# A change to a kernel

A Trainium2 kernel in raw Bass. Each change is traced through the code before it is run; then its result is given, and at the end why.

## The inputs

From the reference program:

~~~python
D_MODEL = 1024
BATCH = 1
SEQ = 256
DEPTH = 2
GDN_HEADS = 4
GDN_DK = 128
GDN_DV = 128
CONV_WIDTH = 4
GDN_CHUNK = 64
ATT_HEADS = 4
ATT_DH = 128
IDX_HEADS = 4
IDX_DH = 64
TOPK_MAX = 256
Q_BLOCK = 128
GLA_HEADS = 4
GLA_DK = D_MODEL // 2 // GLA_HEADS
GLA_DV = D_MODEL // GLA_HEADS
GLA_RANK = 16
GLA_TAU = 16.0
GLA_CHUNK = 64
N_GROUPS = 4
EXPERTS_PER_GROUP = 8
N_EXPERTS = N_GROUPS * EXPERTS_PER_GROUP
TOP_K_EXPERTS = 2
D_EXPERT = 512
MOE_BLOCK = 128
ROPE_THETA = 10000.0
EPS = 1e-6
GDN_QK = GDN_HEADS * GDN_DK
GDN_V = GDN_HEADS * GDN_DV
ATT_W = ATT_HEADS * ATT_DH
EVEN_SPLITS = [GDN_QK, GDN_QK, GDN_V, GDN_V, GDN_HEADS, GDN_HEADS,
               ATT_W, ATT_W, ATT_W, IDX_HEADS * IDX_DH, IDX_DH, IDX_HEADS]
EVEN_IN = int(sum(EVEN_SPLITS))
EVEN_MIX = GDN_V + ATT_W
ODD_SPLITS = [GLA_HEADS * GLA_DK, GLA_HEADS * GLA_DK, GLA_HEADS * GLA_DV,
              GLA_HEADS * GLA_DV, GLA_RANK]
ODD_IN = int(sum(ODD_SPLITS))
ODD_MIX = GLA_HEADS * GLA_DV
def setup_inputs(seed=0):
    out = dict(first_inputs(seed))
    for name, value in second_inputs(seed + 1).items():
        if name != "x":
            out[name + "_2"] = value
    return out
def setup_inputs(seed=0):
    import zlib
    import numpy as np
    out = dict(_drawn_inputs(seed))
    spreads = {}
    factors = {'norm_mix': 2.814,
     'gdn_dt_bias': 8.0,
     'gdn_out_norm': 6.363,
     'gla_b_gate2': 3.718,
     'gla_out_norm': 8.0,
     'router_group_b': 8.0,
     'router_exp_b': 5.638,
     'b_gate_2': 8.0,
     'b_forget_2': 64.0,
     'mla_q_norm_2': 8.0,
     'mla_kv_norm_2': 8.0,
     'conv_b_2': 5.904,
     'conv_ln_g_2': 7.117,
     'conv_ln_b_2': 8.0,
     'b_router_group_2': 8.0,
     'b_router_expert_2': 7.271}
    for name, (base, spread) in spreads.items():
        noise = np.random.default_rng([zlib.crc32(name.encode()), seed]).standard_normal(out[name].shape)
        drawn = base * np.exp(spread * noise) if base else spread * noise
        out[name] = jnp.asarray(drawn.astype(out[name].dtype))
    for name, factor in factors.items():
        out[name] = (out[name] * factor).astype(out[name].dtype)
    return out
~~~

## The kernel

This version passes the check below. Parts that the changes do not touch are left out, as marked.

~~~python
from contextlib import ExitStack
import concourse.bass as bass
import concourse.mybir as mybir
import numpy as np
ALU = mybir.AluOpType
ACT = mybir.ActivationFunctionType
F32 = mybir.dt.float32
I32 = mybir.dt.int32
U32 = mybir.dt.uint32
AX = mybir.AxisListType
P = 128
D = 1024
KD = D // P
S = 256
NT = S // P
H = 4
CH = 64
# ... lines 18 to 31 left out
MIX2 = dict(cq=0, ckv=256, kr=384, sbq=416, sbv=928, conv=1184, fxq=1696, fxv=2208, ff=2464, gate=2468)
def constant_columns():
# ... lines 34 to 39 left out
    def rotation(half, heads, width, first=0):
# ... lines 41 to 53 left out
    half = np.zeros((P, 2, CH))
# ... lines 55 to 118 left out
class Engine:
# ... lines 120 to 125 left out
    def skip(self, name, n=1):
        base, k = self.seen.setdefault(name, (0, 0))
        self.seen[name] = (base, k + n)
    def due(self, name, n=1):
        if self.loops:
            assert name in self.loops[-1][0] or n == 0, f"{name} in a loop"
        self.skip(name, n)
        return self.value(name)
# ... lines 134 to 157 left out
router_ready route_pre route_exp route_done tokens_turned tokens_ready ranks_ready place_ready
# ... lines 159 to 165 stand in the diff
    ctx = ExitStack()
    with ctx:
        slab_words = NR * SLOT + vec_w + 2 * KD * S + 2 * S + 18450
        slab = ctx.enter_context(nc.sbuf_tensor("slab", [P, slab_words], F32))
        psum = ctx.enter_context(nc.psum_tensor("psum", [P, 8, 512], F32))
        sems = {n: ctx.enter_context(nc.semaphore(n)) for n in SIGNALS}
# ... lines 172 to 174 left out
        for s in range(NR):
            sems[f"slot{s}"] = ctx.enter_context(nc.semaphore(f"slot{s}"))
        def view(at, *dims):
            n = int(np.prod(dims))
            assert 0 <= at and at + n <= slab_words, (at, dims, slab_words)
            v = slab[:, at:at + n]
            if len(dims) == 2:
                v = v.rearrange("p (a b) -> p a b", a=dims[0])
            if len(dims) == 3:
                v = v.rearrange("p (a b c) -> p a b c", a=dims[0], b=dims[1])
            return v
        ring = view(0, NR, SLOT)
        VEC = NR * SLOT
        vec = view(VEC, vec_w)
        XO = VEC + vec_w
        xT = view(XO, KD, S)
        HO = XO + KD * S
        hT = view(HO, KD, S)
        cosM, sinM = view(HO + KD * S, S), view(HO + KD * S + S, S)
        AO = HO + KD * S + 2 * S
        AEND = slab_words
        def v(name, *dims):
            at, n = vec_at[name]
            return view(VEC + at, *(dims or (n,)))
        ident, ones = v("ident"), v("ones")
        small = v("small")
        EPS6, EPS5, ONE, LQ, ZERO = (small[:, j:j + 1] for j in range(5))
        def banks(b, n, *dims):
            r = psum[:, b:b + n, :].rearrange("p a b -> p (a b)")
            m = int(np.prod(dims))
            r = r[:, 0:m]
            if len(dims) == 2:
                r = r.rearrange("p (a b) -> p a b", a=dims[0])
            if len(dims) == 3:
                r = r.rearrange("p (a b c) -> p a b c", a=dims[0], b=dims[1])
            return r
        def over(ap, *dims):
            return ap.unsqueeze(1).broadcast_to([ap.shape[0], *dims, ap.shape[-1]])
        def along(ap, n):
            return ap.unsqueeze(len(ap.shape)).broadcast_to([*ap.shape, n])
        mm = nc.tensor.matmul
        V, A, G = nc.vector, nc.scalar, nc.gpsimd
# ... lines 217 to 219 left out
        def sl(s, k, at=0, n=None):
            w = SLOT // k
            return ring[:, s, :].rearrange("p (k n) -> p k n", k=k)[:, :, at:at + (n or w)]
        def fill_cols(w, c0, n, extra=()):
            def f(s):
                r = [(sl(s, KD, 0, n), kxn(w, c0, n))]
                at = n
                for c, m in extra:
                    r.append((sl(s, KD, at, m), kxn(w, c, m)))
                    at += m
                return r
            return f
        def ada_fills(l):
            return [fill_cols(a["ada_w"][l], 512 * j, 512) for j in range(12)]
        def out_fills(w):
            return [fill_cols(w, 512 * j, 512) for j in range(2)]
# ... lines 236 to 261 left out
        def mix2_fills(l):
            w = a["w_in_2"][l]
            def ukv(s):
# ... lines 265 to 267 left out
            def gate(dc):
                def f(s):
                    return [(sl(s, KD)[:, :, 128 * n:128 * n + 128], kxn(w, MIX2["gate"] + n * D + dc * P, P))
                            for n in range(4)]
                return f
            def branch(j):
                def f(s):
# ... lines 275 to 284 stand in the diff
        GLA_FREE = [1, 3, 5, 7, 9, 11, 13, 15, 17]
        GLA_UNITS = 17
        MOE1_FREE = [1, 1, 2, 2, 3, 3]
# ... lines 288 to 297 stand in the diff
                s = at[0] % NR
                if at[2][s] is not None:
                    sp.wait_ge(sems["unit_done"], at[2][s])
                for dst, src in f(s):
                    sp.dma_start(dst, src).then_inc(sems[f"slot{s}"], 16)
# ... lines 303 to 308 left out
            def experts(l, kind, pass_fills, free):
# ... lines 310 to 312 left out
                with sp.Fori(1, passes) as i:
                    for j, f in enumerate(pass_fills(l, i)):
                        s = (at[0] + j) % NR
                        sp.wait_ge(sems["unit_done"], (i - 1) * units + (first + free[j]))
                        for dst, src in f(s):
                            sp.dma_start(dst, src).then_inc(sems[f"slot{s}"], 16)
# ... lines 319 to 331 left out
            sp.wait_ge(sems["x_ready"], 7)
            sp.dma_start(out.rearrange("(k p) n -> p k n", p=P), xT).then_inc(sems["stored"], 16)
            sp.wait_ge(sems["stored"], 16)
# ... lines 335 to 341 left out
        A0 = PER + 144 + 2 * S
        ADA_EARLY = 4
        ADA = 6 * D // 512
        def slot(q, dmas=1):
            s = q.slot % NR
            q.slot += 1
            q.e.wait_ge(sems[f"slot{s}"], q.due(f"slot{s}", 16 * dmas))
            return s
        def accumulate(out_ap, pairs):
            for n, (lhs, rhs) in enumerate(pairs):
                ins = mm(out_ap, lhs, rhs, start=(n == 0), stop=(n == len(pairs) - 1), skip_group_check=True)
# ... lines 353 to 368 stand in the diff
                ins = accumulate(psum[:, b, S * j:S * j + S],
                                 [(sl(s, k)[:, i, c0 + P * j:c0 + P * j + P], src[:, i, :]) for i in range(k)])
            ins.then_inc(sems["unit_done"], 1)
        def pe_tokens(u, s, src, c0, n, tile, k=KD):
            b = u.bank()
            accumulate(psum[:, b, 0:n], [(src[:, i, P * tile:P * tile + P], sl(s, k)[:, i, c0:c0 + n])
                                         for i in range(k)]).then_inc(sems["unit_done"], 1)
        def act_unit(q, b, dst, func=ACT.Copy, n=512, shape=None, **kw):
            q.e.wait_ge(sems["unit_done"], q.due("unit_done"))
            src = psum[:, b % 4, 0:n]
            if shape is not None:
                src = src.rearrange("p (a b) -> p a b", a=shape)
            return A.activation(dst, src, func, **kw).then_inc(sems["lin_read"], 1)
        def pe_square_sum(q, sq, chunks=KD, dst=None, n=S):
            q.e.wait_ge(sems["sq_ready"], q.due("sq_ready"))
            accumulate(banks(7, 1, n) if dst is None else dst,
                       [(ones, sq[:, k, :]) for k in range(chunks)]).then_inc(sems["sum_ready"], 1)
        def act_rstd(q, dst, src, count, eps, bias=None):
            q.e.wait_ge(sems["sum_ready"], q.due("sum_ready"))
            A.activation(dst, src, ACT.Ln, bias=eps, scale=1.0 / count).then_inc(sems["act_step"], 1)
# ... lines 389 to 391 left out
        def act_norm(q):
            A.activation(NSQ, xT, ACT.Square).then_inc(sems["sq_ready"], 1)
            act_rstd(q, rstd[:, 0, :], banks(7, 1, S), D, EPS6).then_inc(sems["rstd_ready"], 1)
        def dve_norm(q, gain, shift, dst):
            q.e.wait_ge(sems["rstd_ready"], q.due("rstd_ready"))
            V.tensor_tensor(dst, xT, over(rstd[:, 0, :], KD), ALU.mult).then_inc(sems["dve_step"], 1)
            q.e.wait_ge(sems["dve_step"], q.due("dve_step"))
# ... lines 399 to 412 left out
            ins.then_inc(sems["unit_done"], 1)
# ... lines 414 to 419 left out
            q.e.wait_ge(sems["unit_done"], q.due("unit_done"))
# ... lines 421 to 442 left out
            V.tensor_tensor(modc, mod_raw, v(f"ada_b{l}"), ALU.add).then_inc(sems["dve_step"], 1)
            q.e.wait_ge(sems["dve_step"], q.due("dve_step"))
        def dve_coef(q, half, gain):
            V.scalar_tensor_tensor(out=coef, in0=modc[:, 24 * half + 8:24 * half + 16], scalar=1.0, in1=gain,
                                   op0=ALU.add, op1=ALU.mult).then_inc(sems["dve_step"], 1)
            q.e.wait_ge(sems["dve_step"], q.due("dve_step"))
# ... lines 449 to 457 left out
                q.e.wait_ge(sems["unit_done"], q.due("unit_done"))
# ... lines 459 to 464 left out
                    ins.then_inc(sems["lin_read"], 1)
            q.skip("lin_read", 3)
            return ins
        class Attention:
# ... lines 469 to 483 left out
                                       op0=ALU.mult, op1=op).then_inc(sems["dve_step"], 1)
                q.e.wait_ge(sems["dve_step"], q.due("dve_step"))
                V.tensor_reduce(self.nmax[:, t, :], lg, AX.X, ALU.max, negate=True).then_inc(sems["max_ready"], 1)
            def act_exp(self, q, t):
                q.e.wait_ge(sems["max_ready"], q.due("max_ready"))
                for j in range(H):
                    ins = A.activation(self.lg[:, t, j, :], self.lg[:, t, j, :], ACT.Exp,
                                       bias=self.nmax[:, t, j:j + 1], accum_out=self.sums[:, t, j:j + 1])
# ... lines 492 to 494 left out
                V.reciprocal(self.sums[:, t, :], self.sums[:, t, :]).then_inc(sems["dve_step"], 1)
                q.e.wait_ge(sems["dve_step"], q.due("dve_step"))
# ... lines 497 to 540 left out
            V.tensor_copy(tab_f, tab_pos).then_inc(sems["dve_step"], 1)
            q.e.wait_ge(sems["dve_step"], q.due("dve_step"))
            for j, pos in ((0, 0), (1, 0), (2, 1)):
                V.tensor_scalar(tab_r, tab_f[:, pos, :], inv[:, j:j + 1], None, ALU.mult).then_inc(sems["dve_step"], 1)
                q.e.wait_ge(sems["dve_step"], q.due("dve_step"))
                V.tensor_scalar(tab_k, tab_r, 1.0 / TWO_PI, ROUND, ALU.mult, ALU.add).then_inc(sems["dve_step"], 1)
                q.e.wait_ge(sems["dve_step"], q.due("dve_step"))
                V.tensor_scalar(tab_k, tab_k, ROUND, None, ALU.subtract).then_inc(sems["dve_step"], 1)
                q.e.wait_ge(sems["dve_step"], q.due("dve_step"))
                V.scalar_tensor_tensor(out=tab_r, in0=tab_k, scalar=-C1, in1=tab_r, op0=ALU.mult, op1=ALU.add).then_inc(sems["dve_step"], 1)
                q.e.wait_ge(sems["dve_step"], q.due("dve_step"))
                V.scalar_tensor_tensor(out=tab_r, in0=tab_k, scalar=-C2, in1=tab_r, op0=ALU.mult, op1=ALU.add).then_inc(sems["dve_step"], 1)
                q.e.wait_ge(sems["dve_step"], q.due("dve_step"))
                V.tensor_scalar(tab_arg[:, j, 0, :], tab_r, PI, -PI, ALU.min, ALU.max)
                V.tensor_scalar(tab_r, tab_r, np.pi / 2, None, ALU.add).then_inc(sems["dve_step"], 1)
                q.e.wait_ge(sems["dve_step"], q.due("dve_step"))
                V.tensor_scalar(tab_k, tab_r, PI, -TWO_PI, ALU.is_gt, ALU.mult).then_inc(sems["dve_step"], 1)
                q.e.wait_ge(sems["dve_step"], q.due("dve_step"))
                V.tensor_tensor(tab_r, tab_r, tab_k, ALU.add).then_inc(sems["dve_step"], 1)
                q.e.wait_ge(sems["dve_step"], q.due("dve_step"))
                ins = V.tensor_scalar(tab_arg[:, j, 1, :], tab_r, PI, -PI, ALU.min, ALU.max)
                if j < 2:
                    ins.then_inc(sems["dve_step"], 1)
                    q.e.wait_ge(sems["dve_step"], q.due("dve_step"))
# ... lines 565 to 584 left out
            ins.then_inc(sems["unit_done"], 1)
# ... lines 586 to 589 left out
            ins.then_inc(sems["unit_done"], 1)
# ... lines 591 to 623 left out
            q.e.wait_ge(sems["lin_read"], q.due("lin_read", 6))
# ... lines 625 to 634 left out
                    ins.then_inc(sems["dve_step"], 1)
                    q.e.wait_ge(sems["dve_step"], q.due("dve_step"))
# ... lines 637 to 651 left out
            q.e.wait_ge(sems["lin_read"], q.due("lin_read", 11))
# ... lines 653 to 657 left out
                V.tensor_tensor(x, x, over(c, n), ALU.mult).then_inc(sems["dve_step"], 1)
                q.e.wait_ge(sems["dve_step"], q.due("dve_step"))
                ins = V.tensor_tensor(x, x, t1[:, 0:n, :], ALU.add)
                if n > 1:
                    ins.then_inc(sems["dve_step"], 1)
                    q.e.wait_ge(sems["dve_step"], q.due("dve_step"))
            ins.then_inc(sems["rope_ready"], 1)
        def pe_dots(q):
            q.e.wait_ge(sems["rope_ready"], q.due("rope_ready"))
            for t in range(NT):
                for h in range(H):
                    half = CH * (h % 2)
# ... lines 670 to 683 left out
                    V.tensor_scalar(score, relu[:, n, :], w, None, ALU.mult).then_inc(sems["dve_step"], 1)
                    q.e.wait_ge(sems["dve_step"], q.due("dve_step"))
                else:
                    V.scalar_tensor_tensor(out=score, in0=relu[:, n, :], scalar=w, in1=score,
                                           op0=ALU.mult, op1=ALU.add).then_inc(sems["dve_step"], 1)
                    q.e.wait_ge(sems["dve_step"], q.due("dve_step"))
# ... lines 690 to 695 left out
                V.max(best, work).then_inc(sems["dve_step"], 1)
                q.e.wait_ge(sems["dve_step"], q.due("dve_step"))
                V.match_replace(work, best, work, TAKEN).then_inc(sems["dve_step"], 1)
                q.e.wait_ge(sems["dve_step"], q.due("dve_step"))
            V.tensor_scalar(keep[:, t, :], work, (NEG + TAKEN) / 2, OFF, ALU.is_gt, ALU.mult).then_inc(sems["dve_step"], 1)
            q.e.wait_ge(sems["dve_step"], q.due("dve_step"))
# ... lines 702 to 716 left out
            A.activation(mix[:, 4:8, :], banks(0, 2, H, S), ACT.Copy).then_inc(sems["attn_read"], 1)
        def dve_sparse(q):
            for t in range(NT):
                dve_keep(q, t).then_inc(sems["dve_step"], 1)
                q.e.wait_ge(sems["dve_step"], q.due("dve_step"))
# ... lines 722 to 725 left out
        TH = NT * H
# ... lines 727 to 749 left out
            A.activation(nsq, cv[:, 0:8, :], ACT.Square).then_inc(sems["sq_ready"], 1)
        def pe_delta_norm(q):
            q.e.wait_ge(sems["sq_ready"], q.due("sq_ready"))
# ... lines 753 to 765 left out
            q.e.wait_ge(sems["dve_step"], q.due("dve_step"))
            V.scalar_tensor_tensor(out=g2, in0=g1, scalar=-1.0, in1=g1, op0=ALU.mult, op1=ALU.max).then_inc(sems["dve_step"], 1)
# ... lines 768 to 794 left out
        def dve_decay2(q):
# ... lines 796 to 799 left out
            crow = banks(4, 2, H, S)
# ... lines 801 to 1066 left out
        att = view(A0 + 13568, 2, TH, CH)
# ... lines 1068 to 1165 left out
        def dve_gla_att(q):
            q.e.wait_ge(sems["att_ready"], q.due("att_ready"))
            half = v("half", 2, CH)
# ... lines 1169 to 1585 left out
        cq, ckv = view(A0, 2, S), view(A0 + 512, S)
        qm, km = view(A0 + 768, H, S), view(A0 + 1792, H, S)
        vm = view(A0 + 2816, NT, S)
        sbq, sbk = view(A0 + 3328, 2, S), view(A0 + 3840, 2, S)
# ... lines 1590 to 1618 stand in the diff
            accumulate(psum[:, b, 0:S], [(sl(s, KD)[:, k, 256:384], xT[:, k, :]) for k in range(KD)])
            accumulate(psum[CH:96, b, S:2 * S], [(sl(s, KD)[:, k, 384:416], xT[:, k, :]) for k in range(KD)])\
                .then_inc(sems["unit_done"], 1)
            b = u.bank()
            for t in range(NT):
                ins = accumulate(psum[:, b, H * t:H * t + H],
                                 [(xT[:, k, P * t:P * t + P], sl(s, KD)[:, k, 416:420]) for k in range(KD)])
            ins.then_inc(sems["unit_done"], 1)
# ... lines 1627 to 1642 stand in the diff
            ukv = ring[:, s, 768:1280].rearrange("p (h n) -> p h n", h=H)
# ... lines 1644 to 1654 left out
            b = u.bank()
# ... lines 1656 to 1691 stand in the diff
                    .then_inc(sems["lin_read"], 1)
                n += 1
            for j in range(2):
                q.e.wait_ge(sems["unit_done"], q.due("unit_done"))
                A.activation(km[0:CH, 2 * j:2 * j + 2, :], psum[0:CH, n % 4, :].rearrange("p (a b) -> p a b", a=2), ACT.Copy)\
# ... lines 1697 to 1702 stand in the diff
            for k in range(2):
                V.scalar_tensor_tensor(out=cq[:, k, :], in0=cq[:, k, :], scalar=g[:, k:k + 1], in1=stat[:, 0, :],
                                       op0=ALU.mult, op1=ALU.mult)
# ... lines 1706 to 1712 stand in the diff
            w, b = w2("conv2_", l, 2, CONV2), w2("conv_b_2", l)
            for j in range(CONV2):
                for c in range(2):
                    x = hp[:, c, j:j + S]
                    if j == 0:
                        ins = V.tensor_scalar(cy[:, c, :], x, w[:, c, 0:1], b[:, c:c + 1], ALU.mult, ALU.add)
                    else:
                        ins = V.scalar_tensor_tensor(out=cy[:, c, :], in0=x, scalar=w[:, c, j:j + 1], in1=cy[:, c, :],
                                                     op0=ALU.mult, op1=ALU.add)
                if j < CONV2 - 1:
                    ins.then_inc(sems["dve_step"], 1)
                    q.e.wait_ge(sems["dve_step"], q.due("dve_step"))
            ins.then_inc(sems["conv_done"], 1)
# ... lines 1726 to 1743 stand in the diff
            q.e.wait_ge(sems["act_step"], q.due("act_step"))
            A.activation(stat[:, 1, :], stat[:, 1, :], ACT.Exp, scale=-0.5, bias=ZERO).then_inc(sems["rstd_ready"], 1)
        def dve_centre(q, x, n):
            q.e.wait_ge(sems["rstd_ready"], q.due("rstd_ready"))
            V.tensor_tensor(x, x, over(stat[:, 0, :], n), ALU.subtract).then_inc(sems["dve_step"], 1)
            q.e.wait_ge(sems["dve_step"], q.due("dve_step"))
            return V.tensor_tensor(x, x, over(stat[:, 1, :], n), ALU.mult)
        def dve_ln(q, g, b):
            dve_variance(q, KD)
            dve_centre(q, xT, KD).then_inc(sems["dve_step"], 1)
            q.e.wait_ge(sems["dve_step"], q.due("dve_step"))
# ... lines 1755 to 1789 stand in the diff
            A.activation(ys[:, 2 * branch:2 * branch + 2, :], banks(0, 1, 2, S), ACT.Copy).then_inc(sems["attn_read"], 1)
        def pe_sb(q):
            q.e.wait_ge(sems["attn_read"], q.due("attn_read"))
            for h in range(H):
                half = slice(CH * (h % 2), CH * (h % 2) + CH)
# ... lines 1795 to 1800 stand in the diff
                mm(o[:, 0:S], v("ntail"), sn[:, h, 0:S], start=True, stop=False, skip_group_check=True)
# ... lines 1802 to 1807 stand in the diff
                vh = lambda t: vsf[:, t, CH * h:CH * h + CH]
                mm(o, vh(0), sz[:, h, 0:S], start=True, stop=False, skip_group_check=True)
                ins = mm(o[:, P:S], vh(1), sz[:, h, S:], start=False, stop=True, skip_group_check=True)
            ins.then_inc(sems["attn_ready"], 1)
        def dve_sb(q):
            q.e.wait_ge(sems["sb_pre"], q.due("sb_pre"))
            z = banks(0, 4, H, 512)[:, :, 0:3 * P]
            V.scalar_tensor_tensor(out=sz, in0=z, scalar=CH ** -0.5, in1=over(v("strict"), H), op0=ALU.mult, op1=ALU.add).then_inc(sems["dve_step"], 1)
            q.e.wait_ge(sems["dve_step"], q.due("dve_step"))
            V.scalar_tensor_tensor(out=sl_, in0=sz, scalar=-1.0, in1=sz, op0=ALU.mult, op1=ALU.max).then_inc(sems["sb_abs"], 1)
            q.e.wait_ge(sems["sb_exp"], q.due("sb_exp"))
# ... lines 1819 to 1836 stand in the diff
            q.e.wait_ge(sems["fox_pre"], q.due("fox_pre"))
            A.activation(lfa, lfa, ACT.Exp, scale=-1.0).then_inc(sems["act_step"], 1)
# ... lines 1839 to 1845 stand in the diff
                g = [lfb[:, t, h:h + 1].broadcast_to([P, P]) for t in range(NT)]
                mm(o[:, 0:P], g[0], v("cum"), start=True, stop=True, skip_group_check=True)
# ... lines 1848 to 1859 stand in the diff
            V.tensor_copy(crow, banks(4, 2, H, S)).then_inc(sems["fox_row"], 1)
            q.e.wait_ge(sems["fox_row"], q.due("fox_row"))
            for t in range(NT):
# ... lines 1863 to 1867 left out
                V.tensor_tensor(x, x, over(v("causal", NT, S)[:, t, :], H), ALU.add).then_inc(sems["dve_step"], 1)
                q.e.wait_ge(sems["dve_step"], q.due("dve_step"))
# ... lines 1870 to 1894 stand in the diff
                                         [(sl(br[n // 2], 4)[:, 2 * (n % 2) + k, P * dc:P * dc + P], ys[:, 2 * n + k, :])
                                          for k in range(2)])
                    ins.then_inc(sems["unit_done"], 1)
                q.skip("gate_read", 2)
            q.skip("gts_read", 3)
            q.e.wait_ge(sems["mix_ready"], q.due("mix_ready"))
# ... lines 1901 to 1924 stand in the diff
                    q.e.wait_ge(sems["gate_read"], q.due("gate_read"))
                    ins = V.tensor_reduce(merged[:, dc, :], pr.rearrange("p n s -> p s n"), AX.X, ALU.add)
                    ins.then_inc(sems["gts_read" if dc < KD - 1 else "mix_ready"], 1)
            for b in range(4):
                q.e.wait_ge(sems["unit_done"], q.due("unit_done"))
                x = xT[:, 2 * b:2 * b + 2, :]
                ins = V.scalar_tensor_tensor(out=x, in0=x, scalar=ALPHA, in1=psum[:, b, :].rearrange("p (a b) -> p a b", a=2),
                                             op0=ALU.mult, op1=ALU.add)
# ... lines 1933 to 1972 stand in the diff
        def _(pe):
            q = Engine(pe)
            q.slot = 0
            q.e.wait_ge(sems["inputs_in"], q.due("inputs_in", 64))
# ... lines 1977 to 1988 left out
            for l in range(2):
                pe_mix2(q, l)
                pe_moe(q, 2 + l, xT, 2)
                pe_sums(q, xT, ysq, KD)
# ... lines 1993 to 1999 stand in the diff
# ... lines 2000 to 2022 left out
        def _(dve):
            q = Engine(dve)
            q.e.wait_ge(sems["inputs_in"], q.due("inputs_in", 64))
# ... lines 2026 to 2078 left out
~~~

## The check

Each version is built for the chip and then run in the instruction-level simulator with its race detector on. The run must end, and the outputs must be finite and agree with the reference within bounds. A version can fail by a data race, a semaphore race, a deadlock, NaN or inf, wrong values, a read of memory that it has not written, or a refusal by the build. The simulator fills memory that was never written with NaN and refuses most reads of bytes that still belong to an earlier tile. The race detector takes semaphore waits and drains, with what follows from them, as order. Queue order serves between TensorE's matmuls and transposes, except in the row-tile case below; on another engine it does not order a compute instruction's write after an earlier compute instruction's read, whatever the distance. It also counts as data races, when nothing orders them, two engines on one PSUM bank and 32-partition quadrant, reads included; two matmuls from different row tiles of one tiling mode into one bank and quadrant; and two Pool instructions in which different Q7 cores both read or both write the same 16 partitions, the cores being counted from each operand's start partition. A wait on an engine's compute instruction covers its earlier compute instructions. Most reads of SBUF or PSUM bytes last written under another tensor's name are refused, padding included.

## Change 1, to the kernel above

~~~diff
--- before.py
+++ after.py
@@ -159,7 +159,7 @@
 gathered xg_ready silu_ready hid_ready hid_turned hidT_ready results_ready gated_ready gated_turned gatedT_ready sum_done
 mla_in mla_norm km_ready sb_pre sb_abs sb_exp sb_soft sb_rev sb_arg sb_prob
 fox_pre fox_exp fox_gate fox_cum fox_row convg_ready conv_sum gate_read
-var_ready branch_read gts_read
+var_ready branch_read gts_read gts_ready fill_read
 stored
 """.split()
 def build(nc, a, vec_at, vec_w, out):
@@ -275,10 +275,10 @@
                     return [(sl(s, 4)[:, 2 * i:2 * i + 2, :],
                              a["w_branch_2"][l, 2 * j + i].rearrange("(k p) n -> p k n", p=P)) for i in range(2)]
                 return f
-            return [fill_cols(w, 0, 416, ((MIX2["ff"], 4),)), fill_cols(w, MIX2["sbq"], 512),
-                    fill_cols(w, MIX2["sbv"], 256, ((MIX2["fxv"], 256),)), fill_cols(w, MIX2["conv"], 512),
-                    fill_cols(w, MIX2["fxq"], 512), ukv] + [gate(dc) for dc in range(4)] + [branch(0), branch(1)] \
-                + [gate(dc) for dc in range(4, KD)] + out_fills(a["w_o_2"][l])
+            return [fill_cols(w, MIX2["conv"], 512), fill_cols(w, 0, 416, ((MIX2["ff"], 4),)), fill_cols(w, MIX2["sbq"], 512),
+                    fill_cols(w, MIX2["sbv"], 256, ((MIX2["fxv"], 256),)), ukv, fill_cols(w, MIX2["fxq"], 512)] \
+                + [gate(dc) for dc in range(4)] + [branch(0), branch(1)] + [gate(dc) for dc in range(4, KD)] \
+                + out_fills(a["w_o_2"][l])
         ADA_FREE = [j + 1 for j in range(12)]
         EVEN_FREE = [2, 4, 6, 9, 11, 13, 15, 17] + [18 + j for j in range(12)] + [31, 33]
         EVEN_UNITS = 33
@@ -288,10 +288,11 @@
         MOE2_FREE = [1, 1, 2, 3, 3, 4]
         UNITS = {1: 3, 2: 4}
         PASSES = {1: E // 2, 2: E // 4}
-        MIX2_FREE = [3, 5, 7, 9, 11, 16, 18, 20, 22, 24, 40, 40, 30, 32, 34, 36, 42, 44]
-        MIX2_UNITS = 44
+        MIX2_FREE = [2, 5, 7, 9, 14, 16, 20, 24, 28, 32, 48, 48, 38, 40, 42, 44, 50, 52]
+        MIX2_UNITS = 52
         @block.sync
         def _(sp):
+            sp.dma_start(vec, a["vec"]).then_inc(sems["inputs_in"], 16)
             sp.dma_start(xT, a["xT"].rearrange("(k p) n -> p k n", p=P)).then_inc(sems["inputs_in"], 16)
             at = [0, 0, [None] * NR]
             def fill(f, free):
@@ -353,16 +354,18 @@
             return ins
         class Units:
             def __init__(self, q):
-                self.q, self.n = q, 0
+                self.q, self.n, self.read = q, 0, 0
+            def need(self, n):
+                q = self.q
+                if n > self.read:
+                    q.e.wait_ge(sems["lin_read"], q.due("lin_read", n - self.read))
+                    self.read = n
             def bank(self):
-                if self.n >= 4:
-                    q = self.q
-                    q.e.wait_ge(sems["lin_read"], q.due("lin_read"))
+                self.need(self.n - 3)
                 self.n += 1
                 return (self.n - 1) % 4
             def end(self):
-                q = self.q
-                q.e.wait_ge(sems["lin_read"], q.due("lin_read", min(4, self.n)))
+                self.need(self.n)
         def pe_features(u, s, src, c0, n=2, k=KD):
             b = u.bank()
             for j in range(n):
@@ -1590,29 +1593,34 @@
         vsf = view(A0 + 4352, NT, 512)
         fxq, fxk = view(A0 + 5376, 2, S), view(A0 + 5888, 2, S)
         ca, cg = view(A0 + 6400, 2, S), view(A0 + 6912, 2, S)
+        cysq = view(A0 + 6400, 2, S)
+        crow = view(A0 + 6400, H, S)
         PADC = CONV2 - 1
         hp = view(A0 + 7424, 2, S + PADC)
+        lnt = view(A0 + 7424, S)
         cy = view(A0 + 8000, 2, S)
-        crow = view(A0 + 8512, H, S)
-        lf = view(A0 + 9536, NT, H)
-        lfa, lfb = view(A0 + 9544, NT, H), view(A0 + 9552, NT, H)
+        lf = view(A0 + 8512, NT, H)
+        lfa, lfb = view(A0 + 8520, NT, H), view(A0 + 8528, NT, H)
         stat = rstd
-        MA0 = A0 + 9568
+        MA0 = A0 + 8544
         mla = Attention(MA0, range(H), 96.0 ** -0.5, CH)
         fox = Attention(MA0, (0, 2, 1, 3), CH ** -0.5, CH)
-        SB0 = MA0 + 3600
-        sz, sl_, sn = (view(SB0 + 1536 * j, H, 3 * P) for j in range(3))
+        sz, sl_, sn = (view(MA0 + 1536 * j, H, 3 * P) for j in range(3))
+        mla_sq = view(MA0, 3, S)
         mt = view(MA0, 2, H, S)
-        gts = view(MA0, 4, 4, S)
-        prod = view(MA0 + 4096, 2, 4, S)
-        merged = view(MA0 + 6144, KD, S)
+        prod = view(MA0, 2, 4, S)
+        merged = view(MA0 + 2048, KD, S)
         ysq = view(MA0, KD, S)
+        gts = view(MA0 + 4608, 4, 4, S)
         ys = hT
         def w2(n, l, *dims):
             return v(f"{n}{l}", *dims)
         def pe_mix2_in(q, l):
             u = Units(q)
             q.e.wait_ge(sems["x_ready"], q.due("x_ready", 5 if l == 0 else 1))
+            s = slot(q)
+            for n in range(2):
+                pe_features(u, s, xT, 2 * P * n)
             s = slot(q, 2)
             pe_features(u, s, xT, 0)
             b = u.bank()
@@ -1627,16 +1635,12 @@
             s = slot(q)
             for n in range(2):
                 pe_features(u, s, xT, 2 * P * n)
-            s = slot(q, 2)
-            for t in range(NT):
-                pe_tokens(u, s, xT, 0, 512, t)
-            for j in range(2):
-                s = slot(q)
-                for n in range(2):
-                    pe_features(u, s, xT, 2 * P * n)
             q.e.wait_ge(sems["sq_ready"], q.due("sq_ready"))
             accumulate(psum[:, 7, 0:S], [(ones, mla_sq[:, k, :]) for k in range(2)])
             mm(psum[:, 7, S:2 * S], ones, mla_sq[:, 2, :], start=True, stop=True).then_inc(sems["sum_ready"], 1)
+            s = slot(q, 2)
+            for t in range(NT):
+                pe_tokens(u, s, xT, 0, 512, t)
             s = slot(q, 2)
             q.e.wait_ge(sems["mla_norm"], q.due("mla_norm"))
             uq = ring[:, s, 0:768].rearrange("p (k n) -> p k n", k=2)
@@ -1656,36 +1660,34 @@
             for t in range(NT):
                 ins = mm(psum[:, b, S * t:S * t + S], ckv[:, P * t:P * t + P], ukv[:, :, CH:2 * CH], start=True, stop=True)
             ins.then_inc(sems["unit_done"], 1)
+            s = slot(q)
+            pe_features(u, s, xT, 0)
+            u.need(13)
+            pe_mla_rotate(q)
+            pe_features(u, s, xT, 2 * P)
             u.end()
-        mla_sq = view(MA0, 3, S)
         def act_mix2_in(q):
-            n = 0
-            act_unit(q, n, cq, shape=2)
+            act_unit(q, 0, ca, shape=2)
+            act_unit(q, 1, cg, ACT.Sigmoid, shape=2)
+            act_unit(q, 2, cq, shape=2)
             q.e.wait_ge(sems["unit_done"], q.due("unit_done"))
-            A.activation(ckv, psum[:, 1, 0:S], ACT.Copy)
-            A.activation(km[CH:96, :, :], psum[CH:96, 1, S:2 * S].unsqueeze(1).broadcast_to([32, H, S]), ACT.Copy)\
+            A.activation(ckv, psum[:, 3, 0:S], ACT.Copy)
+            A.activation(km[CH:96, :, :], psum[CH:96, 3, S:2 * S].unsqueeze(1).broadcast_to([32, H, S]), ACT.Copy)\
                 .then_inc(sems["lin_read"], 1)
-            act_unit(q, 2, lf, n=NT * H, shape=NT)
-            n = 3
-            for dst in (sbq, sbk):
-                act_unit(q, n, dst, shape=2)
-                n += 1
-            for t in range(NT):
-                act_unit(q, n, vsf[:, t, :])
-                n += 1
-            act_unit(q, n, ca, shape=2)
-            act_unit(q, n + 1, cg, ACT.Sigmoid, shape=2)
-            n += 2
-            for dst in (fxq, fxk):
-                act_unit(q, n, dst, shape=2)
-                n += 1
+            act_unit(q, 4, lf, n=NT * H, shape=NT)
             A.activation(mla_sq[:, 0:2, :], cq, ACT.Square)
             A.activation(mla_sq[:, 2, :], ckv, ACT.Square).then_inc(sems["sq_ready"], 1)
+            act_unit(q, 5, sbq, shape=2)
+            act_unit(q, 6, sbk, shape=2)
             q.e.wait_ge(sems["sum_ready"], q.due("sum_ready"))
             A.activation(stat[:, 0, :], psum[:, 7, 0:S], ACT.Ln, bias=EPS5, scale=1.0 / 256)
             A.activation(stat[:, 1, :], psum[:, 7, S:2 * S], ACT.Ln, bias=EPS5, scale=1.0 / 128).then_inc(sems["act_step"], 1)
             q.e.wait_ge(sems["act_step"], q.due("act_step"))
             A.activation(stat, stat, ACT.Exp, scale=-0.5, bias=ZERO).then_inc(sems["rstd_ready"], 1)
+            n = 7
+            for t in range(NT):
+                act_unit(q, n, vsf[:, t, :])
+                n += 1
             for j in range(2):
                 q.e.wait_ge(sems["unit_done"], q.due("unit_done"))
                 A.activation(qm[0:96, 2 * j:2 * j + 2, :], psum[0:96, n % 4, :].rearrange("p (a b) -> p a b", a=2), ACT.Copy)\
@@ -1697,6 +1699,39 @@
                     .then_inc(sems["lin_read"], 1)
                 n += 1
             act_unit(q, n, vm, shape=2)
+            act_unit(q, n + 1, fxq, shape=2)
+            act_unit(q, n + 2, fxk, shape=2)
+        def pe_fill(q, n, bank):
+            pe_fill_read(q)
+            for i in range(n):
+                dc, j = q.filled // 4, q.filled % 4
+                if j == 0:
+                    q.gate_slot = slot(q, 4)
+                accumulate(psum[:, bank, S * i:S * i + S],
+                           [(sl(q.gate_slot, KD)[:, k, P * j:P * j + P], xT[:, k, :]) for k in range(KD)])\
+                    .then_inc(sems["unit_done"], 1)
+                q.filled += 1
+            q.unread += 1
+        def pe_fill_read(q):
+            q.e.wait_ge(sems["fill_read"], q.due("fill_read", q.unread))
+            q.unread = 0
+        def act_fill(q, l, n, bank):
+            q.e.wait_ge(sems["unit_done"], q.due("unit_done", n))
+            b = w2("b_gate_2", l)
+            for i in range(n):
+                dc, j = q.filled // 4, q.filled % 4
+                ins = A.activation(gts[:, dc, j, :], psum[:, bank, S * i:S * i + S], ACT.Identity,
+                                   bias=b[:, j * KD + dc:j * KD + dc + 1])
+                q.filled += 1
+            ins.then_inc(sems["fill_read"], 1)
+        FILL = dict(mla_logits=[(2, 7)], mla_turn=[(1, 7)], mla_values=[(1, 7)], sb_pre=[(2, 7), (1, 6)], sb_rev=[(2, 3)],
+                    fox_logits=[(2, 7)], fox_turn=[(1, 7)], fox_values=[(2, 7), (2, 6)])
+        def pe_fills(q, where):
+            for n, bank in FILL[where]:
+                pe_fill(q, n, bank)
+        def act_fills(q, l, where):
+            for n, bank in FILL[where]:
+                act_fill(q, l, n, bank)
         def dve_mla_norm(q, l):
             q.e.wait_ge(sems["rstd_ready"], q.due("rstd_ready"))
             g = w2("q_norm_2", l)
@@ -1706,7 +1741,7 @@
             V.scalar_tensor_tensor(out=ckv, in0=ckv, scalar=w2("kv_norm_2", l), in1=stat[:, 1, :],
                                    op0=ALU.mult, op1=ALU.mult).then_inc(sems["mla_norm"], 1)
         def dve_conv2(q, l):
-            q.e.wait_ge(sems["lin_read"], q.due("lin_read", 11))
+            q.e.wait_ge(sems["lin_read"], q.due("lin_read", 2))
             V.memset(hp[:, :, 0:PADC], 0.0)
             V.tensor_tensor(hp[:, :, PADC:], ca, cg, ALU.mult).then_inc(sems["dve_step"], 1)
             q.e.wait_ge(sems["dve_step"], q.due("dve_step"))
@@ -1726,18 +1761,17 @@
         def act_squares(q, dst, src, ready):
             q.e.wait_ge(sems[ready], q.due(ready))
             A.activation(dst, src, ACT.Square).then_inc(sems["sq_ready"], 1)
-        def pe_sums(q, src, sq, n):
+        def pe_sums(q, src, sq, n, bank=7):
             q.e.wait_ge(sems["sq_ready"], q.due("sq_ready"))
-            accumulate(psum[:, 7, 0:S], [(ones, src[:, k, :]) for k in range(n)])
-            accumulate(psum[:, 7, S:2 * S], [(ones, sq[:, k, :]) for k in range(n)]).then_inc(sems["moment_ready"], 1)
-        def dve_variance(q, n):
+            accumulate(psum[:, bank, 0:S], [(ones, src[:, k, :]) for k in range(n)])
+            accumulate(psum[:, bank, S:2 * S], [(ones, sq[:, k, :]) for k in range(n)]).then_inc(sems["moment_ready"], 1)
+        def dve_variance(q, n, bank=7):
             q.e.wait_ge(sems["moment_ready"], q.due("moment_ready"))
-            V.tensor_scalar(stat, banks(7, 1, 2, S), 1.0 / (n * P), None, ALU.mult).then_inc(sems["dve_step"], 1)
+            V.tensor_scalar(stat, banks(bank, 1, 2, S), 1.0 / (n * P), None, ALU.mult).then_inc(sems["dve_step"], 1)
             q.e.wait_ge(sems["dve_step"], q.due("dve_step"))
             V.tensor_tensor(lnt, stat[:, 0, :], stat[:, 0, :], ALU.mult).then_inc(sems["dve_step"], 1)
             q.e.wait_ge(sems["dve_step"], q.due("dve_step"))
             V.tensor_tensor(stat[:, 1, :], stat[:, 1, :], lnt, ALU.subtract).then_inc(sems["var_ready"], 1)
-        lnt = view(A0 + 8512, S)
         def act_deviation(q):
             q.e.wait_ge(sems["var_ready"], q.due("var_ready"))
             A.activation(stat[:, 1, :], stat[:, 1, :], ACT.Ln, bias=EPS5).then_inc(sems["act_step"], 1)
@@ -1755,35 +1789,46 @@
             for k in range(KD):
                 ins = V.tensor_scalar(xT[:, k, :], xT[:, k, :], g[:, k:k + 1], b[:, k:k + 1], ALU.mult, ALU.add)
             return ins
-        def pe_mla(q):
-            for x in (qm, km):
+        def pe_mla_rotate(q):
+            for n, x in enumerate((qm, km)):
                 for j in range(2):
-                    ins = mm(psum[0:96, (0 if x is qm else 2) + j, :], v("rot_m")[0:96, 0:96],
+                    ins = mm(psum[0:96, 4 + 2 * n + j, :], v("rot_m")[0:96, 0:96],
                              x[0:96, 2 * j:2 * j + 2, :].rearrange("p a b -> p (a b)"), start=True, stop=True)
             ins.then_inc(sems["rot_ready"], 1)
+        def pe_mla(q):
             q.e.wait_ge(sems["rope_ready"], q.due("rope_ready"))
             mla.pe_logits(q, lambda j, t: (qm[0:96, j, P * t:P * t + P], km[0:96, j, :]))
+            pe_sums(q, cy, cysq, 2, 6)
+            pe_fills(q, "mla_logits")
             mla.pe_turn(q)
+            pe_fills(q, "mla_turn")
             mla.pe_values(q, lambda h, t: vm[:, t, CH * h:CH * h + CH], branch_out)
+            pe_fills(q, "mla_values")
         def branch_out(h):
             return banks(0, 1, 2, S)[CH * (h % 2):CH * (h % 2) + CH, h // 2, :]
-        def dve_mla(q):
+        def dve_rotate(q):
             q.e.wait_ge(sems["rot_ready"], q.due("rot_ready"))
-            q.e.wait_ge(sems["lin_read"], q.due("lin_read", 5))
             for n, x in enumerate((qm, km)):
-                V.tensor_tensor(mt[0:96, n], banks(2 * n, 2, H, S)[0:96], over(sinM[0:96], H), ALU.mult)
+                V.tensor_tensor(mt[0:96, n], banks(4 + 2 * n, 2, H, S)[0:96], over(sinM[0:96], H), ALU.mult)
                 V.tensor_tensor(x[0:96], x[0:96], over(cosM[0:96], H), ALU.mult).then_inc(sems["dve_step"], 1)
                 q.e.wait_ge(sems["dve_step"], q.due("dve_step"))
                 ins = V.tensor_tensor(x[0:96], x[0:96], mt[0:96, n], ALU.add)
             ins.then_inc(sems["rope_ready"], 1)
+        def dve_mla(q):
             for t in range(NT):
                 mla.dve_max(q, t, over(v("causal", NT, S)[:, t, :], H))
+            dve_variance(q, 2, 6)
             for t in range(NT):
                 mla.dve_probs(q, t)
-        def act_attention(q, att, branch):
+            dve_centre(q, cy, 2).then_inc(sems["convg_ready"], 1)
+        def act_attention(q, l, att, branch, name):
             for t in range(NT):
                 att.act_exp(q, t)
+            if branch == 0:
+                act_deviation(q)
+            act_fills(q, l, name + "_logits")
             att.act_turned(q)
+            act_fills(q, l, name + "_turn")
             act_branch(q, branch)
         def act_branch(q, branch):
             q.e.wait_ge(sems["attn_ready"], q.due("attn_ready"))
@@ -1795,6 +1840,8 @@
                 mm(psum[:, h, 0:S], sbk[half, h // 2, 0:P], sbq[half, h // 2, :], start=True, stop=True)
                 ins = mm(psum[:, h, S:3 * P], sbk[half, h // 2, P:S], sbq[half, h // 2, P:S], start=True, stop=True)
             ins.then_inc(sems["sb_pre"], 1)
+            pe_fills(q, "sb_pre")
+            pe_fill_read(q)
             q.e.wait_ge(sems["sb_soft"], q.due("sb_soft"))
             for h in range(H):
                 o = psum[:, 4 + h, :]
@@ -1802,6 +1849,7 @@
                 mm(o[:, P:S], v("nones"), sn[:, h, S:], start=False, stop=True, skip_group_check=True)
                 ins = mm(o[:, S:3 * P], v("ntail"), sn[:, h, S:], start=True, stop=True, skip_group_check=True)
             ins.then_inc(sems["sb_rev"], 1)
+            pe_fills(q, "sb_rev")
             q.e.wait_ge(sems["sb_prob"], q.due("sb_prob"))
             for h in range(H):
                 o = branch_out(h)
@@ -1819,18 +1867,22 @@
             V.scalar_tensor_tensor(out=sn, in0=sz, scalar=0.0, in1=sl_, op0=ALU.max, op1=ALU.add).then_inc(sems["sb_soft"], 1)
             q.e.wait_ge(sems["sb_rev"], q.due("sb_rev"))
             V.tensor_tensor(sz, sz, banks(4, 4, H, 512)[:, :, 0:3 * P], ALU.add).then_inc(sems["sb_arg"], 1)
-        def act_sb(q):
+        def act_sb(q, l):
             q.e.wait_ge(sems["sb_abs"], q.due("sb_abs"))
             A.activation(sl_, sl_, ACT.Exp, scale=-1.0).then_inc(sems["act_step"], 1)
             q.e.wait_ge(sems["act_step"], q.due("act_step"))
             A.activation(sl_, sl_, ACT.Ln, bias=ONE).then_inc(sems["sb_exp"], 1)
+            act_fills(q, l, "sb_pre")
             q.e.wait_ge(sems["sb_arg"], q.due("sb_arg"))
             A.activation(sz, sz, ACT.Exp).then_inc(sems["sb_prob"], 1)
+            act_fills(q, l, "sb_rev")
             act_branch(q, 1)
         def dve_forget(q, l):
+            q.e.wait_ge(sems["lin_read"], q.due("lin_read", 3))
             V.tensor_tensor(lf, lf, over(w2("b_forget_2", l), NT), ALU.add).then_inc(sems["dve_step"], 1)
             q.e.wait_ge(sems["dve_step"], q.due("dve_step"))
             V.scalar_tensor_tensor(out=lfa, in0=lf, scalar=-1.0, in1=lf, op0=ALU.mult, op1=ALU.max).then_inc(sems["fox_pre"], 1)
+        def dve_forget2(q):
             q.e.wait_ge(sems["fox_exp"], q.due("fox_exp"))
             V.scalar_tensor_tensor(out=lfb, in0=lf, scalar=0.0, in1=lfa, op0=ALU.min, op1=ALU.subtract).then_inc(sems["fox_gate"], 1)
         def act_forget(q):
@@ -1839,7 +1891,6 @@
             q.e.wait_ge(sems["act_step"], q.due("act_step"))
             A.activation(lfa, lfa, ACT.Ln, bias=ONE).then_inc(sems["fox_exp"], 1)
         def pe_fox(q):
-            q.e.wait_ge(sems["attn_read"], q.due("attn_read"))
             q.e.wait_ge(sems["fox_gate"], q.due("fox_gate"))
             for j, h in enumerate(fox.order):
                 o = banks(4, 2, H, S)[:, j, :]
@@ -1848,12 +1899,18 @@
                 mm(o[:, P:S], g[0], ones, start=True, stop=False, skip_group_check=True)
                 ins = mm(o[:, P:S], g[1], v("cum"), start=False, stop=True, skip_group_check=True)
             ins.then_inc(sems["fox_cum"], 1)
+            pe_fill_read(q)
+            q.e.wait_ge(sems["attn_read"], q.due("attn_read"))
             half = lambda h: slice(CH * (h % 2), CH * (h % 2) + CH)
             fox.pe_logits(q, lambda j, t: (fxq[half(fox.order[j]), fox.order[j] // 2, P * t:P * t + P],
                                            fxk[half(fox.order[j]), fox.order[j] // 2, :]))
+            pe_fills(q, "fox_logits")
             q.e.wait_ge(sems["fox_row"], q.due("fox_row"))
             fox.pe_turn(q)
+            pe_fills(q, "fox_turn")
             fox.pe_values(q, lambda h, t: vsf[:, t, S + CH * h:S + CH * h + CH], branch_out)
+            pe_fills(q, "fox_values")
+            pe_fill_read(q)
             q.e.wait_ge(sems["attn_read"], q.due("attn_read"))
         def dve_fox(q):
             q.e.wait_ge(sems["fox_cum"], q.due("fox_cum"))
@@ -1870,25 +1927,21 @@
                 V.tensor_reduce(fox.nmax[:, t, :], x, AX.X, ALU.max, negate=True).then_inc(sems["max_ready"], 1)
             for t in range(NT):
                 fox.dve_probs(q, t)
-        def pe_merge(q, l):
+        def pe_merge(q):
             q.e.wait_ge(sems["branch_read"], q.due("branch_read"))
-            br = None
+            br = [slot(q, 2), slot(q, 2)]
             for half in range(2):
-                u = Units(q)
                 if half == 1:
+                    u = Units(q)
                     q.e.wait_ge(sems["gts_read"], q.due("gts_read", 4))
-                for j in range(4):
-                    s = slot(q, 4)
-                    for n in range(2):
-                        pe_features(u, s, xT, 2 * P * n)
-                u.end()
-                if half == 0:
-                    br = [slot(q, 2), slot(q, 2)]
+                    for j in range(4):
+                        s = slot(q, 4)
+                        for n in range(2):
+                            pe_features(u, s, xT, 2 * P * n)
+                    u.end()
                 for j in range(4):
                     dc = 4 * half + j
-                    if dc >= 2 and dc != 4 and dc != 5:
-                        pass
-                    if 2 <= j:
+                    if j >= 2:
                         q.e.wait_ge(sems["gate_read"], q.due("gate_read"))
                     for n in range(4):
                         ins = accumulate(banks(4 + 2 * (j % 2), 2, 4, S)[:, n, :],
@@ -1901,24 +1954,30 @@
             pe_out(q, merged)
         def act_merge(q, l):
             b = w2("b_gate_2", l)
+            for j in range(4):
+                A.activation(gts[:, j], gts[:, j], ACT.Sigmoid).then_inc(sems["gts_ready"], 1)
+            q.skip("unit_done", 4)
+            for j in range(4):
+                for n in range(4):
+                    if n % 2 == 0:
+                        q.e.wait_ge(sems["unit_done"], q.due("unit_done"))
+                    if j == 0 and n == 0:
+                        q.e.wait_ge(sems["gts_read"], q.due("gts_read", 4))
+                    ins = A.activation(gts[:, j, n, :], psum[:, (2 * j + n // 2) % 4, S * (n % 2):S * (n % 2) + S], ACT.Sigmoid,
+                                       bias=b[:, n * KD + 4 + j:n * KD + 5 + j])
+                    if n % 2 == 1:
+                        ins.then_inc(sems["lin_read"], 1)
+            q.skip("gts_read", 3)
+            q.skip("unit_done", 8)
+        def dve_merge(q):
+            q.skip("lin_read", 11)
+            q.skip("unit_done", 16)
             for half in range(2):
+                if half == 1:
+                    q.skip("unit_done", 8)
                 for j in range(4):
                     dc = 4 * half + j
-                    for n in range(4):
-                        if n % 2 == 0:
-                            q.e.wait_ge(sems["unit_done"], q.due("unit_done"))
-                        ins = A.activation(gts[:, j, n, :], psum[:, (2 * j + n // 2) % 4, S * (n % 2):S * (n % 2) + S], ACT.Sigmoid,
-                                           bias=b[:, n * KD + dc:n * KD + dc + 1])
-                        if n % 2 == 1:
-                            ins.then_inc(sems["lin_read"], 1)
-                q.skip("unit_done", 4)
-            q.skip("unit_done", 4)
-        def dve_merge(q):
-            for half in range(2):
-                q.skip("unit_done", 8)
-                q.e.wait_ge(sems["lin_read"], q.due("lin_read", 8))
-                for j in range(4):
-                    dc = 4 * half + j
+                    q.e.wait_ge(sems["gts_ready" if half == 0 else "lin_read"], q.due("gts_ready" if half == 0 else "lin_read", 1 + half))
                     q.e.wait_ge(sems["unit_done"], q.due("unit_done"))
                     pr = prod[:, j % 2]
                     V.tensor_tensor(pr, banks(4 + 2 * (j % 2), 2, 4, S), gts[:, j], ALU.mult).then_inc(sems["gate_read"], 1)
@@ -1933,40 +1992,41 @@
                 ins.then_inc(sems["lin_read" if b < 3 else "conv_sum"], 1)
             q.skip("lin_read", 3)
         def pe_mix2(q, l):
+            q.filled = q.unread = 0
             pe_mix2_in(q, l)
             pe_mla(q)
             pe_sb(q)
             pe_fox(q)
-            pe_sums(q, cy, cysq, 2)
-            pe_merge(q, l)
+            pe_merge(q)
             pe_sums(q, xT, ysq, KD)
-        cysq = view(SB0, 2, S)
         def act_mix2(q, l):
+            q.filled = 0
             act_mix2_in(q)
-            act_attention(q, mla, 0)
-            act_sb(q)
             act_forget(q)
-            act_attention(q, fox, 3)
             act_squares(q, cysq, cy, "conv_done")
-            act_deviation(q)
+            act_attention(q, l, mla, 0, "mla")
+            act_fills(q, l, "mla_values")
             q.e.wait_ge(sems["convg_ready"], q.due("convg_ready"))
             g, b = w2("conv_ln_g_2", l), w2("conv_ln_b_2", l)
             for k in range(2):
                 ins = A.activation(ys[:, 4 + k, :], cy[:, k, :], ACT.Silu, scale=g[:, k:k + 1], bias=b[:, k:k + 1])
             ins.then_inc(sems["branch_read"], 1)
+            act_sb(q, l)
+            act_attention(q, l, fox, 3, "fox")
+            act_fills(q, l, "fox_values")
             act_merge(q, l)
             act_squares(q, ysq, xT, "conv_sum")
             act_deviation(q)
         def dve_mix2(q, l):
             q.skip("unit_done", 16)
+            dve_conv2(q, l)
             dve_mla_norm(q, l)
-            dve_conv2(q, l)
+            dve_forget(q, l)
+            dve_rotate(q)
             dve_mla(q)
+            dve_forget2(q)
             dve_sb(q)
-            dve_forget(q, l)
             dve_fox(q)
-            dve_variance(q, 2)
-            dve_centre(q, cy, 2).then_inc(sems["convg_ready"], 1)
             dve_merge(q)
             dve_ln(q, w2("ln1_g_2", l), w2("ln1_b_2", l)).then_inc(sems["norm_ready"], 1)
         @block.tensor
@@ -1993,7 +2053,6 @@
         @block.scalar
         def _(act):
             q = Engine(act)
-            act.dma_start(vec, a["vec"]).then_inc(sems["inputs_in"], 16)
             for j, n in enumerate(("positions", "positions_2")):
                 act.dma_start(tab_pos[:, j, :], a[n].broadcast_to([P, S])).then_inc(sems["inputs_in"], 16)
             q.e.wait_ge(sems["inputs_in"], q.due("inputs_in", 64))
~~~

### Trace

1. Hunks in diff order.
 - Signals `gts_ready`, `fill_read` are added.
 - The slot fill list becomes conv, cq, sbq, sbv, ukv, fxq, gates 0-3, two branches, gates 4-7, out. `MIX2_FREE`/`MIX2_UNITS` become 52-based. The `vec` DMA moves to the sync queue.
 - `Units` gets `need`.
 - Views: `cysq` and `crow` at A0+6400, `lnt` at A0+7424, `lf*` at A0+8512, `MA0` at A0+8544; `sz/sl_/sn`, `mla_sq`, `mt`, `prod`, `merged` at or above MA0; `gts` at MA0+4608.
 - `pe_mix2_in`/`act_mix2_in` are reordered, with rotation inside, into banks 4-7.
 - Gate matmuls for dc 0-3 become "fills" in banks 7, 6, 3, copied to `gts` by `act_fill`.
 - `dve_conv2`, `dve_forget` counts change; sums and variance take a bank (6 for conv).
 - Merge: half 0 sigmoids `gts` in place; `gts_read`, `gts_ready`, `lin_read` counts change. The drivers are reordered.

2. Do slots match fills? The PE takes `slot(q)` conv, `slot(q, 2)` cq+ff, `slot(q)` sbq, `slot(q, 2)` sbv+fxv, `slot(q, 2)` ukv, `slot(q)` fxq, then `slot(q, 4)` per four fills, `br` twice with 2, four gates with 4, then out. The DMA counts agree with the list. Units: 2, 5, 7, 9, then qm 2, km 2, vm 1 = 14, fxq and fxk = 16. FILL sums 2+1+1+2+1+2+2+1+2+2 = 16, giving 20, 24, 28, 32. Merge half 0 adds 4 (36), gates 38-44, half 1 ends at 48, out 50 and 52. All of `MIX2_FREE` agrees.

3. `inputs_in`: two DMAs on sync plus two on ACT still give 64.

4. `Units.need`: the fifth bank needs 1, the sixteenth 12, `end` 16. Totals equal the old ones. Before `pe_mla_rotate`, `u.need(13)` covers ACT's qm and km copies (units 10-13). DVE reads qm and km behind `rot_ready`, so it inherits that order. Bank 7's sums were read by ACT before unit 13, so rotation may take it.

5. DVE counts. `lin_read`: 2 + 3, then skip 11 = 16; then 2 per j in half 1 = 8. `unit_done`: 16 skipped in `dve_mix2`, 16 fills, 4, 8, 4, 4 = 52. ACT: 16, 16 fills, 4 skipped, 8 waited, 8 skipped = 52. `gts_read`: DVE makes 7; PE and ACT each consume 4 + 3. `attn_read`: three increments, and PE waits at `pe_sb`, inside `pe_fox`, and at its end. `rstd_ready`, `sq_ready`, `moment_ready` come three apiece in consistent order.

6. Can the new order deadlock? PE reaches `rot_ready` needing `x_ready`, the filled slots, ACT's units and `sq_ready`, and `mla_norm`. ACT's `act_forget` needs `fox_pre`, which DVE posts before `dve_rotate`. ACT's `act_deviation` needs `var_ready`, which needs `pe_sums`, issued right after the logits. `pe_fill_read` always awaits a fill that ACT takes without needing a later PE item: in `sb_pre`, ACT is first held by `sb_abs`, and PE has already posted `sb_pre`. No cycle appears in the printed lines.

7. Memory overlap. `gts` begins where `sn` ends (3·1536 = 4608). `prod` ends at 2048, `merged` at 4096, below `gts`. `cysq` overwrites `ca` after `conv_done`. `crow` follows `fox_cum`, posted by PE after it read `cysq`. `lnt` over `hp` follows `moment_ready`, which follows `conv_done`. These are ordered.

8. PSUM banks of fills. The conv sums in bank 6 follow `rope_ready`, so the DVE rotation reads are over. The sb fill in bank 3 follows `sb_soft`, so DVE has finished with z there. `pe_fill_read` precedes the writes to banks 4-7 in `pe_sb`. The banks of `pe_turn` are in left-out lines; an Attention area of 3600 words would fit three banks of turned blocks, but this is not settled here.

9. Does anything order ACT's reads of `cq` and `ckv` after its own writes? The new sequence is `act_unit(q, 2, cq, shape=2)`, the ckv and km copies (unit 3), `act_unit(q, 4, lf, ...)`, then `A.activation(mla_sq[:, 0:2, :], cq, ACT.Square)` and `A.activation(mla_sq[:, 2, :], ckv, ACT.Square)`. The cq copy raises `lin_read` to 3, and the km copy behind ckv raises it to 4. The last ACT wait before the squares is `unit_done` 5, for the `lf` unit. That unit is PE's fifth bank: `self.need(self.n - 3)` with n = 4 is `need(1)`, so PE waited only for `lin_read` 1, the `ca` copy. Nothing waited for 3 or 4.

10. Did the old order have the same hole? There the squares stood after all eleven units. PE's eleventh unit waited for `lin_read` 7, so ACT's `unit_done` 11 carried the cq and ckv writes back to ACT. The move to follow unit 4 loses that chain. In other printed places the kernel guards such pairs, as in Ln, `act_step` wait, Exp.

11. Might ACT queue order serve for a read after a write? The check takes waits and drains as order, and between compute instructions grants queue order only on TensorE, except in the row-tile case. The Trainium skill's page "VectorE: DVE Perf Modes" says same-engine read-after-write without a semaphore can be stale, naming a ScalarE accumulator used by the next op, and that the vendor's compiler treats such a pair as needing a semaphore. No drain stands between. The pair is an unordered write and read of SBUF in every run.

12. A second place: `act_fill` for the last fox fill (2 in bank 6) writes `gts[:, 3, 2]` and `gts[:, 3, 3]` and raises `fill_read`. ACT goes straight into `A.activation(gts[:, j], gts[:, j], ACT.Sigmoid)`. For j = 3 it reads and rewrites those bytes with no wait since the fill; `gts_read` is waited only afterwards. The earlier fills are ordered, since PE waits `fill_read` before the next fill and ACT then waits `unit_done`. The last two are not.

13. Weighing: counts, slots, deadlock and overlays close. Both faults lie on the ACT queue; the cq/ckv squares are met first, in the first mix2 layer, on every schedule. If the detector granted ACT queue order, no other printed fault would remain. The forecast is a data race in SBUF on `cq`/`ckv`, with the `gts` sigmoid behind it.

Verdict before the run: it fails with a data race (chance of passing: 22 in 100).

### Result

The version failed with a data race.

~~~text
RaceCondition: Single-core race (core 0)
READ(slab) without proper synchronization with prior op WRITE(slab) which is Activation instruction #296, but this READ is only synchronized with Activation instructions through #294.
Prior Instruction I-6071 : ACT Activation wait:S[unit_done]>=161 out=[dt.float32@slab_set+35312:[[53106, 128], [1, 512]]] in=[dt.float32@psum_set+1024:[[4096, 128], [1, 512]], 0, 1, 0] func=ActivationFunctionType.Copy  update:S[lin_read]++1
Current Instruction I-6077 : ACT Activation out=[dt.float32@slab_set+43856:[[53106, 128], [1, 512]]] in=[dt.float32@slab_set+35312:[[53106, 128], [1, 512]], 0, 1, 0] func=ActivationFunctionType.Square 
~~~

## Trying a fix

Steps 9 and 10 found this. I-6071 is the `cq` copy, `unit_done` 161; I-6077 is its `Square`, synchronized only through #294. `act_step` on the `ckv` copy supplies the order for both inputs. Step 12's `gts` slip gets a wait for all ten `fill_read` counts.

~~~diff
--- before.py
+++ after.py
@@ -1672,8 +1672,9 @@
             act_unit(q, 2, cq, shape=2)
             q.e.wait_ge(sems["unit_done"], q.due("unit_done"))
-            A.activation(ckv, psum[:, 3, 0:S], ACT.Copy)
+            A.activation(ckv, psum[:, 3, 0:S], ACT.Copy).then_inc(sems["act_step"], 1)
             A.activation(km[CH:96, :, :], psum[CH:96, 3, S:2 * S].unsqueeze(1).broadcast_to([32, H, S]), ACT.Copy)\
                 .then_inc(sems["lin_read"], 1)
             act_unit(q, 4, lf, n=NT * H, shape=NT)
+            q.e.wait_ge(sems["act_step"], q.due("act_step"))
             A.activation(mla_sq[:, 0:2, :], cq, ACT.Square)
             A.activation(mla_sq[:, 2, :], ckv, ACT.Square).then_inc(sems["sq_ready"], 1)
@@ -1955,4 +1956,5 @@
         def act_merge(q, l):
             b = w2("b_gate_2", l)
+            q.e.wait_ge(sems["fill_read"], q.due("fill_read", sum(len(f) for f in FILL.values())))
             for j in range(4):
                 A.activation(gts[:, j], gts[:, j], ACT.Sigmoid).then_inc(sems["gts_ready"], 1)
~~~

The `act_step` wait covers the `ckv` copy and the earlier `cq` copy. The `fill_read` wait covers the last two `gts` writes; `FILL` holds ten entries per layer. Both signals are raised by ACT before its wait, so neither wait can deadlock. The added `act_step` count is likely safe, since only ACT is seen waiting on it. Left-out bank choices in `pe_turn`, beside the fills in bank 7, remain the main risk. Chance of passing: 70 in 100.

The patched version passed the check.

The run bears out the missing order from the `cq` and `ckv` copies to their squares, and the patch cures it; the patched version was not run on a chip. The `fill_read` hunk was not run alone, so the `gts` slip is not proven. Its wait holds all four sigmoids for the last fill though only `gts[:, 3]` needs it. The forecast's bank risk was a guess at left-out lines.

## Why change 1 failed

The deciding rule is the checker's, shown by the message: queue order on ACT does not order this read after the write; a wait or a drain must. Before the change, PE's eleventh bank carried both copies back to ACT.

Harm on a chip is unclear. The vector engine page measured stale same-engine reads, a ScalarE accumulator case included, but says one intervening DVE op removed them. Here three ACT instructions stand between each copy and its square, so that measurement does not show whether a chip would read stale data here.

The trace in hindsight. Step 9 decided it, and its `need(1)` arithmetic fits the message's limit.

Step 5 is false where it says `rstd_ready`, `sq_ready`, `moment_ready` "come three apiece": inside one mix2 layer `moment_ready` comes twice (conv sums, then `xT` sums), the other two three times. Nothing rested on it.

Step 8's "would fit three banks of turned blocks" was a guess over left-out lines and left open; the patched version, with those banks unchanged, raised no objection in the simulator.

Step 12's second fault stands by the same rule, though no run showed it. The patched version lacks it, since ACT there first waits for all ten `fill_read` increments.

To carry over. When an instruction outside TensorE that reads an earlier output of its own engine is moved earlier, recount which of that engine's earlier instructions its waits cover, directly or through another engine. Where the producer is not among them and no drain stands between, add a wait or a drain, or move the reader back. Four-bank rotation here covers only units at least four places earlier.
